# A change to a kernel

A Trainium2 kernel in raw Bass. Each change is traced through the code before it is run; then its result is given, and at the end why.

## The inputs

From the reference program:

~~~python
D_MODEL = 1024
BATCH = 1
SEQ = 256
DEPTH = 2
HEAD_DIM = 64
N_HEADS_A = 4
N_HEADS_B = 4
N_HEADS_C = 4
N_HEADS_D = 4
WA = N_HEADS_A * HEAD_DIM
WB = N_HEADS_B * HEAD_DIM
WC = N_HEADS_C * HEAD_DIM
WD = N_HEADS_D * HEAD_DIM
MIX_WIDTH = WA + WB + WC + WD
DIFF_HALF = HEAD_DIM // 2
Q_BLOCK = 128
MOBA_BLOCK = 256
MOBA_TOPK = 3
DSA_Q_RANK = 128
DSA_KV_RANK = 128
IDX_HEADS = 4
IDX_DIM = 64
DSA_TOPK_MAX = 256
T5_BUCKETS = 32
T5_MAX_DIST = 128
N_BIAS_HEADS = N_HEADS_A + N_HEADS_B + N_HEADS_D
D_FF = 2816
CONV_WIDTH = 3
EPS = 1e-6
NEG = -1e30
SPLIT_SIZES = (WA, WA, WA,
               WB, WB, WB,
               WC, WC, WC, N_HEADS_C, WC,
               DSA_Q_RANK, DSA_KV_RANK, IDX_DIM, IDX_HEADS)
IN_COLS = sum(SPLIT_SIZES)
kernel_name = "hybrid_parallel_heads_diff_moba_fox_dsa_convffn"
_drawn_inputs = setup_inputs
def setup_inputs(seed: int = 0) -> dict:
    key = jax.random.key(seed)
    ks = jax.random.split(key, 20)
    f32 = jnp.float32
    def nrm(k, shape, scale):
        return jax.random.normal(k, shape, f32) * scale
    return {
        "x": nrm(ks[0], (BATCH, SEQ, D_MODEL), 1.0),
        "c": nrm(ks[1], (BATCH, D_MODEL), 1.0),
        "w_ada": nrm(ks[2], (DEPTH, D_MODEL, 6 * D_MODEL), D_MODEL ** -0.5),
        "b_ada": nrm(ks[3], (DEPTH, 6 * D_MODEL), 0.02),
        "norm1_gain": 1.0 + nrm(ks[4], (DEPTH, D_MODEL), 0.02),
        "w_in": nrm(ks[5], (DEPTH, D_MODEL, IN_COLS), D_MODEL ** -0.5),
        "f_bias": 2.0 + nrm(ks[6], (DEPTH, N_HEADS_C), 0.5),
        "diff_lambda": nrm(ks[7], (DEPTH, 4, DIFF_HALF), 0.1),
        "diff_subln_gain": 1.0 + nrm(ks[8], (DEPTH, HEAD_DIM), 0.02),
        "w_dq_up": nrm(ks[9], (DEPTH, DSA_Q_RANK, WD), DSA_Q_RANK ** -0.5),
        "w_didx_q": nrm(ks[10], (DEPTH, DSA_Q_RANK, IDX_HEADS * IDX_DIM), DSA_Q_RANK ** -0.5),
        "w_dkv_up": nrm(ks[11], (DEPTH, DSA_KV_RANK, 2 * WD), DSA_KV_RANK ** -0.5),
        "w_out": nrm(ks[12], (DEPTH, MIX_WIDTH, D_MODEL), MIX_WIDTH ** -0.5),
        "t5_table": nrm(ks[13], (T5_BUCKETS, N_BIAS_HEADS), 0.5),
        "norm2_gain": 1.0 + nrm(ks[14], (DEPTH, D_MODEL), 0.02),
        "w_ffn_up": nrm(ks[15], (DEPTH, D_MODEL, 2 * D_FF), D_MODEL ** -0.5),
        "ffn_conv_w": nrm(ks[16], (DEPTH, CONV_WIDTH, 2 * D_FF), CONV_WIDTH ** -0.5),
        "ffn_conv_b": nrm(ks[17], (DEPTH, 2 * D_FF), 0.02),
        "w_ffn_down": nrm(ks[18], (DEPTH, D_FF, D_MODEL), D_FF ** -0.5),
        "final_gain": 1.0 + nrm(ks[19], (D_MODEL,), 0.02),
    }
def setup_inputs(seed=0):
    import zlib
    import numpy as np
    out = dict(_drawn_inputs(seed))
    spreads = {}
    factors = {'norm1_gain': 4.199,
     'diff_lambda': 3.941,
     'diff_subln_gain': 7.942,
     'norm2_gain': 2.919,
     'ffn_conv_b': 3.515,
     'final_gain': 2.887}
    for name, (base, spread) in spreads.items():
        noise = np.random.default_rng([zlib.crc32(name.encode()), seed]).standard_normal(out[name].shape)
        drawn = base * np.exp(spread * noise) if base else spread * noise
        out[name] = __import__('jax').numpy.asarray(drawn.astype(out[name].dtype))
    for name, factor in factors.items():
        out[name] = (out[name] * factor).astype(out[name].dtype)
    return out
~~~

## The kernel

This version passes the check below. Parts that the changes do not touch are left out, as marked.

~~~python
import math
from contextlib import ExitStack
import concourse.bass as bass
import numpy as np
from concourse import mybir
F32 = mybir.dt.float32
F32R = mybir.dt.float32r
ACT = mybir.ActivationFunctionType
ALU = mybir.AluOpType
AX = mybir.AxisListType
P = 128
EPS = 1e-6
BIG = 1e30
TAKEN = -3e38
D_MODEL, SEQ, DEPTH, D_FF = 1024, 256, 2, 2816
HEAD, HALF, HEADS = 64, 32, 4
GROUP = HEADS * HEAD
KT = D_MODEL // P
TT = SEQ // P
UC = 256
# ... lines 21 to 23 left out
TOPK = min(256, SEQ // 4)
REPEAT = 32
C_FC = 9 * GROUP
IN_COLS = C_FC + HEADS + GROUP + 2 * P + HEAD + HEADS
TAIL = IN_COLS - C_FC
T_GC, T_LAT = HEADS, HEADS + GROUP
T_KIDX = T_LAT + 2 * P
T_WIDX = T_KIDX + HEAD
# ... lines 32 to 34 left out
NI = len(IN_UNITS)
NO = D_MODEL // UC
PER_LAYER = NI + NO + 3 * STEPS
RAW = 3
MAPS = [(0, h, c) for h in range(4) for c in range(2)] + [(g, h, 0) for g in (1, 3, 2) for h in range(4)]
TURNS = [0, 1, 3, 2]
OUT_K = [k for g in TURNS for k in (2 * g, 2 * g + 1)]
NM = len(MAPS)
# ... lines 43 to 48 stand in the diff
SCALE = [HALF ** -0.5, HEAD ** -0.5, HEAD ** -0.5, HEAD ** -0.5]
V_BADA, V_N1, V_N2, V_CB = 0, 48, 56, 64
V_W0, V_W1 = 128, 128 + 2 * FT
V_W2, V_FIN = 256, 256 + 2 * FT
VROWS = [64 + 2 * FT, 4 * FT, 2 * FT + KT]
def bucket_rows():
    y = np.arange(384)
    dist = SEQ - 1 - y
# ... lines 57 to 61 left out
    rows = np.zeros((BUCKETS + 1, 384), np.float32)
    rows[bucket, y] = dist >= 0
    rows[BUCKETS] = dist < 0
    return rows
# ... lines 66 to 84 left out
def direct_units():
    units = [("ada", 0, u) for first in range(0, SETUP_ADA, 2) for u in pair_units(0, first)]
    for l in range(DEPTH):
        for e in layer_schedule(l):
            if e[0] == "latents":
                units.append(("dsa", l, 0))
            elif e[0] == "pair":
# ... lines 92 to 96 left out
    return units
def layer_schedule(l):
    s = []
    pairs = [("pair", l, u) for u in range(PAIR_FROM[l], PAIR_TO, 2)]
    late = list(pairs)
    gap = GAP_PAIRS.get(2 * l, [])
    choose = [("choose", r) for r in range(TOPK // 8)]
# ... lines 104 to 120 stand in the diff
        s.extend(("probs", v) for v in scored)
        values(turned)
        turned = scored
        m = at[0]
        at[0] += 2
        scored = [m // 2] if MAPS[m][0] == 0 else [m - HEADS, m + 1 - HEADS]
# ... lines 127 to 133 stand in the diff
        s.append(choose.pop(0))
    def pair():
        s.append(late[0])
    def pair_turn():
        s.append(("pair_turn",) + late.pop(0)[1:])
    if l == 0:
        s += [("unit", 0, 6, KT), ("evac", 0), ("split_hi", 3), ("unit", 1, 6, KT), ("evac", 1), ("unit", 2, 6, KT),
              ("evac", 2), ("narrow", 0), ("split_lo", 3), ("latents_norm", 0), ("split_hi", 4), ("split_lo", 4),
              ("forget", 0), ("unit", 3, 0, KT), ("evac", 3), ("latents", 0), ("split_hi", 5), ("split_lo", 5)]
    else:
# ... lines 144 to 146 left out
        s += [("split_hi", 3), ("latents_norm", 0), ("split_lo", 3), ("unit", 2, 0, 4)]
        s += [("pair_turn",) + p for p in gap[0:1]]
        s += [("unit", 2, 4, KT), ("evac", 2), ("latents", 0)]
        s += [("pair_turn",) + p for p in gap[1:2]]
        s += [("split_hi", 4), ("split_lo", 4)]
        s += [("split_hi", 5), ("split_lo", 5), ("forget", 0)]
        s += [("unit", 3, 0, KT), ("evac", 3), ("latents_up", 0)]
    def first_half(i):
        s.append(("unit", i, 0, KT // 2))
    def second_half(i):
        s.extend([("unit", i, KT // 2, KT), ("evac", i)])
    if l:
        split(6)
    first_half(4)
    if l == 0:
        s.append(("latents_up", 0))
        split(6)
    second_half(4)
    s += [("index", 0), ("index", 1), ("forget_up", 0), ("index", 2), ("index", 3)]
    split(7)
    first_half(5)
    maps()
    second_half(5)
# ... lines 170 to 229 stand in the diff
    s.append(("split_hi", NI + 2))
    s += [("probs", m) for m in scored]
    s += [("unit", NI, 0, 2), ("turn", 1), ("split_lo", NI + 2)]
    values(turned)
    s += [("unit", NI + 1, 0, 2), ("turn", 2)]
    values(scored)
    pair()
    s += [("unit", NI, 2, 4), ("unit", NI + 1, 2, 4)]
    pair_turn()
    s += [("unit", NI, 4, 6), ("turn", 3), ("unit", NI + 1, 4, 6), ("unit", NI + 2, 0, 3)]
    assert not late and not choose and at[0] == NM
    for i, k0 in ((NI, 6), (NI + 1, 6), (NI + 2, 3), (NI + 3, 0)):
        s.append(("unit", i, k0, KT))
        if i + RAW < NI + NO + 2:
            s.append(("split_hi", i + RAW))
        s.append(("resid", i - NI))
        if i + RAW < NI + NO + 2:
            s.append(("split_lo", i + RAW))
    s.append(("mean", NO - 1))
    return s
def trunk(nc, x, c, w_ada, b_ada, norm1_gain, w_in, f_bias, diff_lambda, diff_subln_gain, w_dq_up,
# ... lines 251 to 253 left out
    DSLOTS = 4
# ... lines 255 to 257 left out
    with ExitStack() as ctx:
        def sb(name, shape, dt=F32):
            return ctx.enter_context(nc.sbuf_tensor(name, shape, dt))
        def sem(name):
            return ctx.enter_context(nc.semaphore(name))
        bank = [ctx.enter_context(nc.psum_tensor(f"bank{i}", [P, 512], F32)) for i in range(8)]
# ... lines 264 to 275 left out
        v_sb = sb("v_sb", [P, 4, TT, GROUP])
        tail = sb("tail", [P, TT, TAIL])
        bias = sb("bias", [P, 3 * HEADS, SEQ])
# ... lines 279 to 281 left out
        heads_out = sb("heads_out", [P, 4, TT, GROUP])
# ... lines 283 to 292 left out
        upto = sb("upto", [P, SEQ])
# ... lines 294 to 296 left out
        lam_ex = sb("lam_ex", [P, DEPTH * 2])
        nlam = sb("nlam", [P, DEPTH])
        gain64 = sb("gain64", [P, DEPTH, HEAD])
        fb = sb("fb", [P, DEPTH, HEADS])
        tab = sb("tab", [BUCKETS + 1, 3 * HEADS])
        lat_ss = sb("lat_ss", [P, 4])
        fz = sb("fz", [P, 4, TT * HEADS])
# ... lines 304 to 309 stand in the diff
        c_rows = sb("c_rows", [KT, P])
        pair = sb("pair", [P, TT, 4, HEAD])
        half = sb("half", [P, 8])
        nrm = sb("nrm", [P, TT * HEADS])
        score = sb("score", [P, 3, P])
        toeplitz = nc.dram_tensor("toeplitz", (3 * HEADS, REPEAT, 384), F32, kind="Internal").ap()
        soft = [work[:, 384 * i:384 * i + 384].rearrange("p (b k) -> p b k", b=3) for i in range(3)]
        probT = [work[:, 1152 + 384 * i:1536 + 384 * i].rearrange("p (b q) -> p b q", b=3) for i in range(3)]
        heads_flat = heads_out[:, :, :, :].rearrange("p g t n -> p (g t n)")
        relu = [heads_flat[:, 512 + 384 * i:896 + 384 * i].rearrange("p (b k) -> p b k", b=3) for i in range(2)]
        latT = heads_flat[:, 0:512].rearrange("p (w t) -> p w t", w=2)
        narrow = work[0:NARROW, 768:768 + SEQ]
        ki_twice = work[:, 1664:1920].rearrange("p (t a d) -> p t a d", t=TT, a=2)
        latn = work[:, 1152:1664].rearrange("p (t w d) -> p t w d", t=TT, w=2)
        lf_wide = v_sb[:, 1:3, :, :].rearrange("p g t n -> p (g t n)").rearrange("p (c q) -> p c q", c=TT * HEADS)
# ... lines 325 to 327 left out
        wide = work[:, 0:KT * SEQ].rearrange("p (k t) -> p k t", k=KT)
# ... lines 329 to 331 left out
        x_tok = heads_out[:, :, :, :].rearrange("p g t n -> p (g t n)").rearrange("p (t n) -> p t n", t=TT)
        rows_in = v_sb[:, 0:3, :, :].rearrange("p g t n -> p (g t n)")[:, 0:DEPTH * 384].rearrange(
            "p (l r n) -> p l r n", l=DEPTH, r=3)
        rstd = bank[7][:, SEQ:2 * SEQ]
        final = v_sb[:, :, :, :].rearrange("p g t n -> p (g t n)").rearrange("p (k t) -> p k t", k=KT)
# ... lines 337 to 360 left out
        unit_used = sem("unit_used")
# ... lines 362 to 373 left out
        first_half = sem("first_half")
# ... lines 375 to 381 left out
        in_read = sem("in_read")
# ... lines 383 to 400 left out
        own_ready = sem("own_ready")
        low_ready = sem("low_ready")
        exp_ready = sem("exp_ready")
        t_ready = sem("t_ready")
        pt_act = sem("pt_act")
        pt_dve = sem("pt_dve")
        pv_ready = sem("pv_ready")
# ... lines 408 to 413 stand in the diff
        up_ready = sem("up_ready")
        gate_exp = sem("gate_exp")
        finT_ready = sem("finT_ready")
        down_ready = sem("down_ready")
        sub_done = sem("sub_done")
        sub_ss = sem("sub_ss")
        sub_root = sem("sub_root")
        turn_hi = sem("turn_hi")
# ... lines 422 to 430 left out
        def unit_no(l, i):
            return PER_LAYER * l + i
# ... lines 433 to 457 left out
        def turn_into(n):
            s = slice(2 * TURNS[n], 2 * TURNS[n] + 2)
            return (mlp_hi[:, :, :], mlp_lo[:, :, :]) if n == 0 else (act_hi[:, s, :], act_lo[:, s, :])
# ... lines 461 to 473 left out
        for l in range(DEPTH):
            for e in schedules[l]:
                if e[0] == "pair":
# ... lines 477 to 485 left out
        multiplied_no = {k: n for n, k in enumerate(k for k in sum_no if k not in scaled_no)}
        product_no = {}
        for e in DIRECT:
            if e[0] == "dsa" or e[1:] not in sum_no:
                product_no[e] = len(product_no)
        SC = HEADS + NM
        turn_order = []
# ... lines 493 to 499 stand in the diff
        act_frees, dve_frees, freed_by = 0, 0, []
        for n, k in enumerate(turn_order):
            if k[0] == "turn":
                freed_by.append(("lo", k[1]))
            elif n % 2 == 0:
                act_frees += 1
                freed_by.append(("act", act_frees))
            else:
                dve_frees += 1
                freed_by.append(("dve", dve_frees))
        def wait_turned(eng, l, n, slack=0):
            kind, k = freed_by[n]
            if kind == "act":
                eng.wait_ge(pt_act, act_frees * l + k)
            elif kind == "dve":
                eng.wait_ge(pt_dve, dve_frees * l + k)
            else:
                eng.wait_ge(turn_lo, 4 * l + k + 1)
        block = ctx.enter_context(nc.Block())
        @block.sync
        def _(sp):
            def rows(t, first, src, n):
                sp.dma_start(rows_in[first:first + n, :, t, :], src.rearrange("l (r n) -> r l n", n=P)).then_inc(
                    rows_sem[min(t, 1)], 16)
            def load_direct(a):
# ... lines 525 to 527 left out
                slot = direct[a % DSLOTS]
# ... lines 529 to 532 left out
                else:
                    sp.dma_start(slot[:, 0:256], w_dq_up[l]).then_inc(direct_in[a % DSLOTS], 16)
                    sp.dma_start(slot[:, 256:512], w_didx_q[l]).then_inc(direct_in[a % DSLOTS], 16)
                    sp.dma_start(slot[:, 512:1024], w_dkv_up[l]).then_inc(direct_in[a % DSLOTS], 16)
            def load_unit(l, i):
# ... lines 538 to 541 left out
                if i < NI:
                    kind, g, width = IN_UNITS[i]
                    c0 = C_FC + g if kind == "tail" else 3 * GROUP * g + GROUP * "qkv".index(kind)
                    src = w_in[l].rearrange("(k p) n -> p k n", p=P)[:, :, c0:c0 + width]
                    dst = dst[:, 0:KT * width].rearrange("p (k n) -> p k n", k=KT)
                else:
                    src = w_out[l].rearrange("(k p) n -> p k n", p=P)[:, :, (i - NI) * UC:(i - NI + 1) * UC]
                    dst = dst[:, :].rearrange("p (k n) -> p k n", k=KT)
                sp.dma_start(dst, src).then_inc(raw_in[n % RAW], 16)
            def load_mlp(l, o, what, j):
# ... lines 552 to 554 left out
                if what == "down":
                    src = w_ffn_down[l, j * UC:(j + 1) * UC, :].rearrange("(f p) n -> p f n", p=P)
                    dst = dst[:, :].rearrange("p (f n) -> p f n", f=2)
                else:
                    c0 = j * UC + (D_FF if what == "value" else 0)
                    src = w_ffn_up[l].rearrange("(k p) n -> p k n", p=P)[:, :, c0:c0 + UC]
                    dst = dst[:, :].rearrange("p (k n) -> p k n", k=KT)
                sp.dma_start(dst, src).then_inc(raw_in[n % RAW], 16)
            def load_bias():
                sp.wait_ge(toep_out, 16)
                for q in range(0, P, REPEAT):
                    sp.dma_start(bias[q:q + REPEAT, :, :],
                                 bass.AP(tensor=toeplitz.tensor, offset=P - 1 - q,
                                         ap=[[384 - 1, REPEAT], [384 * REPEAT, 3 * HEADS], [1, SEQ]])).then_inc(
# ... lines 569 to 636 left out
        def _(pool):
# ... lines 638 to 647 left out
            nc.gpsimd.affine_select(out=upto[:, :], in_=upto[:, :], compare_op=ALU.is_ge, fill=0.0, base=0,
                                    pattern=[[1, SEQ]], channel_multiplier=-1).then_inc(consts, 1)
            def ada_sum(l, u):
# ... lines 651 to 654 left out
                else:
                    pool.wait_ge(direct_in[a % DSLOTS], direct_value(a))
                    nc.gpsimd.tensor_tensor(w[:, :].rearrange("p (k n) -> p k n", k=KT),
                                            w[:, :].rearrange("p (k n) -> p k n", k=KT),
                                            cond[:, :, 0:1].to_broadcast([P, KT, UC]), ALU.mult).then_inc(pool_scaled, 1)
# ... lines 660 to 726 left out
        def _(pe):
# ... lines 728 to 828 left out
            def last_out_unit(l):
# ... lines 830 to 833 left out
                for b, c in ((3, 0), (4, 1)):
# ... lines 835 to 837 left out
                    mm.then_inc(unit_used if c else first_half, 1)
# ... lines 839 to 887 left out
            def scores(l, first):
                for part in range(2):
                    for m in (first, first + 1):
# ... lines 891 to 893 left out
                        elif part == 0:
                            pe.wait_ge(low_ready, 2 * (NM * l + m - 2) + 2)
                        if part == 0 and g < 3:
                            pe.wait_ge(in_read, NI * l + 3 * g + 5)
# ... lines 898 to 905 left out
            for l in range(DEPTH):
# ... lines 907 to 909 left out
                for e in schedules[l]:
                    st, i = e[0], e[1]
                    if st == "unit":
                        if 2 <= i < NI + 2 and (l, i) != (0, 2):
                            pe.wait_ge(in_read, NI * l + i - 1)
                        elif i >= NI + 2:
                            pe.wait_ge(low_ready, 2 * NM * (l + 1))
# ... lines 917 to 922 left out
                        if e[3] == KT:
                            mm.then_inc(unit_used, 1)
# ... lines 925 to 931 left out
                    elif st == "narrow":
                        pe.wait_ge(in_read, NI * l + 1)
# ... lines 934 to 963 left out
                    elif st == "index":
                        pe.wait_ge(up_read, 4 * l + 4)
                        for h in (i,):
# ... lines 967 to 969 left out
                            r = slice((h % 2) * HEAD, (h % 2) * HEAD + HEAD)
# ... lines 971 to 974 left out
                    elif st == "forget_up":
# ... lines 976 to 984 left out
                        for h in range(HEADS):
                            b = bank[4 + h // 2][:, (h % 2) * SEQ:(h % 2 + 1) * SEQ]
# ... lines 987 to 990 left out
                    elif st == "scores":
                        scores(l, i)
                    elif st == "probs":
                        n = turn_no[("probs", i)]
                        if n >= 2:
                            wait_turned(pe, l, n - 2)
                        else:
# ... lines 998 to 1003 stand in the diff
                            mm = pe.transpose(bank[4 + n % 2][:, b * P:(b + 1) * P], soft[first_map(i) % 3][:, b, :],
                                              ident[:, :])
                        mm.then_inc(t_ready, 1)
                    elif st == "values":
                        g, h, comp = MAPS[first_map(i)]
                        slot, quad = i % 4, i // 4
                        wait_turned(pe, l, turn_no[("probs", i)])
                        if slot == 0 and quad > 0:
                            pe.wait_ge(o_read, 4 * l + quad)
                        if g < 3:
                            pe.wait_ge(in_read, NI * l + 3 * g + 6)
                        pt = probT[i % 3]
                        o = bank[6][:, :].rearrange("p (t s d) -> p t s d", t=TT, s=4)
                        v = v_sb[:, g, :, h * HEAD:(h + 1) * HEAD]
                        pe.matmul(o[:, 0, slot, :], pt[:, 0, :], v[:, 0, :], start=True, stop=True)
# ... lines 1019 to 1028 stand in the diff
                                                  heads_out[:, TURNS[i], t, w * P:(w + 1) * P], ident[:, :])
                        mm.then_inc(t_ready, 1)
                def up_first():
                    for which, k0, k1 in [(which, k, k + 1) for k in range(KT // 2) for which in range(2)] + [
                            (0, KT // 2, KT), (1, KT // 2, KT)]:
                        mm = unit_product(l, NI + NO + which, bank[which], None if which else KT * (norm + 1), k0, k1)
                        if k1 == KT:
                            mm.then_inc(unit_used, 1)
                def up(j, which):
                    pe.wait_ge(conv_read, 2 * (STEPS * l + j - 1) + which + 1)
                    unit_product(l, NI + NO + 3 * j - 1 + which, bank[which]).then_inc(unit_used, 1)
                def down_product(j):
                    o = 3 * j + 4 if j < STEPS - 1 else 3 * STEPS - 1
                    n = unit_no(l, NI + NO + o)
# ... lines 1043 to 1046 left out
                    for ct in range(KT):
                        if j == 0 and ct == 4:
                            pe.wait_ge(mod_ready, turned[0])
                        for f in range(2):
                            s = slice(ct * P, (ct + 1) * P)
# ... lines 1052 to 1055 left out
                    mm.then_inc(unit_used, 1)
# ... lines 1057 to 1079 left out
        def _(act):
            def split_hi(n, width=UC):
                wait_raw(act, n)
                if n >= RAW:
                    act.wait_ge(unit_used, n - RAW + 1)
                nc.scalar.activation(w_hi[n % RAW][:, 0:KT * width], raw[n % RAW][:, 0:KT * width],
                                     ACT.Copy).then_inc(hi_done, 1)
# ... lines 1087 to 1092 left out
            def take_rows(l, u):
# ... lines 1094 to 1096 left out
                nc.scalar.activation(ada_row[:, :], pair_bank(l, u)[:, :], ACT.Copy).then_inc(ada_rows, 1)
            def ada_scale(l, u):
# ... lines 1099 to 1101 left out
                for k in range(KT):
                    ins = nc.scalar.activation(w[:, k * UC:(k + 1) * UC], w[:, k * UC:(k + 1) * UC], ACT.Identity,
                                               scale=cond[:, k, 0:1])
                ins.then_inc(ada_scaled, 1)
# ... lines 1106 to 1116 left out
            nc.scalar.activation(vec[:, :, 0:VROWS[0]], bank[1][:, 0:DEPTH * P].rearrange(
                "p (l r) -> p l r", l=DEPTH)[:, :, 0:VROWS[0]], ACT.Copy).then_inc(vec_in, 1)
# ... lines 1119 to 1123 left out
            for l in range(DEPTH):
                for t in (1, 2):
                    n, c0 = vector_rows(l, t), P * (2 * l + t - 1)
                    nc.scalar.activation(vec[:, l, P * t:P * t + n], bank[0][:, c0:c0 + n], ACT.Copy).then_inc(vec_in, 1)
# ... lines 1128 to 1131 left out
            nc.scalar.activation(diag[:, :], bank[4][0:3 * HEADS, 0:384], ACT.Copy, scale=-1.0).then_inc(diag_ready, 1)
# ... lines 1133 to 1137 left out
            for l in range(DEPTH):
# ... lines 1139 to 1142 left out
                for e in schedules[l]:
# ... lines 1144 to 1146 left out
                    elif st == "narrow":
                        act.wait_ge(narrow_turned, l + 1)
                        nc.scalar.activation(tail[:, :, TAIL - NARROW:TAIL], bank[6][:, 0:TT * NARROW].rearrange(
                            "p (t n) -> p t n", t=TT), ACT.Copy).then_inc(narrow_read, 1)
                    elif st == "pair" or (st == "pair_turn" and tuple(e[1:]) in GAP_BANK):
                        take_rows(e[1], e[2])
                    elif st == "evac":
                        kind, g, width = IN_UNITS[i]
                        act.wait_ge(unit_used, unit_no(l, i) + 1)
                        src = unit_bank(l, i)[:, 0:2 * width].rearrange("p (t n) -> p t n", t=2)
                        if width < P:
                            nc.scalar.activation(narrow, bank[i % 2][0:width, 0:SEQ], ACT.Copy).then_inc(in_read, 1)
                        elif kind == "tail":
                            nc.scalar.activation(tail[:, :, g:g + width], src, ACT.Copy).then_inc(in_read, 1)
                        elif kind == "v":
                            nc.scalar.activation(v_sb[:, g, :, :], src, ACT.Copy).then_inc(in_read, 1)
                        else:
                            nc.scalar.activation(qkT[:, g, "qk".index(kind), :, :], src, ACT.Copy,
                                                 scale=-SCALE[g] if kind == "q" else 1.0).then_inc(in_read, 1)
                    elif st == "latents_norm":
                        act.wait_ge(narrow_read, l + 1)
                        nc.scalar.activation(ki_twice, tail[:, :, T_KIDX:T_KIDX + HEAD].unsqueeze(2).to_broadcast(
                            [P, TT, 2, HEAD]), ACT.Copy).then_inc(ki_ready, 1)
                    elif st == "latents":
                        act.wait_ge(latT_ready, l + 1)
                        nc.scalar.activation(latT[:, :, :], bank[6][:, :].rearrange("p (w t) -> p w t", w=2),
                                             ACT.Copy).then_inc(latT_read, 1)
                        nc.scalar.activation(kiT[:, :], bank[4][:, 0:SEQ], ACT.Copy).then_inc(latT_read, 1)
                    elif st == "latents_up":
                        two = lambda b: bank[b][:, :].rearrange("p (t n) -> p t n", t=2)
                        act.wait_ge(up_ready, 3 * l + 1)
                        nc.scalar.activation(qkT[:, 3, 0, :, :], two(2), ACT.Copy, scale=-SCALE[3]).then_inc(up_read, 1)
                        act.wait_ge(up_ready, 3 * l + 2)
                        nc.scalar.activation(qiT[:, :, :], two(3), ACT.Copy,
                                             scale=HEAD ** -0.5 * HEADS ** -0.5).then_inc(up_read, 1)
                        act.wait_ge(up_ready, 3 * l + 3)
                        nc.scalar.activation(qkT[:, 3, 1, :, :], two(4), ACT.Copy).then_inc(up_read, 1)
                        wait_used(act, direct_at[("dsa", l, 0)])
                        nc.scalar.activation(v_sb[:, 3, :, :], two(5), ACT.Copy).then_inc(up_read, 1)
                    elif st == "forget":
                        act.wait_ge(fz_ready, 2 * l + 2)
                        nc.scalar.activation(fz[:, 1, :], fz[:, 1, :], ACT.Exp, scale=-1.0).then_inc(fe_ready, 1)
                        nc.scalar.activation(gate_c, gate_c, ACT.Tanh,
                                             scale=0.5).then_inc(gate_exp, 1)
# ... lines 1191 to 1199 left out
                    elif st == "forget_up":
                        act.wait_ge(cum_ready, 2 * l + 1)
                        nc.scalar.activation(ncq[:, :], bank[7][:, 128:128 + TT * HEADS], ACT.Copy,
                                             scale=-1.0).then_inc(ncq_ready, 1)
# ... lines 1204 to 1207 left out
                        for h in range(HEADS):
                            ck = bank[4 + h // 2][:, (h % 2) * SEQ:(h % 2 + 1) * SEQ]
                            nc.scalar.activation(own_bias[:, h, 0, :], ck[:, 0:P], ACT.Identity, bias=ncq[:, h:h + 1])
                            nc.scalar.activation(own_bias[:, h, 1:3, :], ck.rearrange("p (b k) -> p b k", b=2),
                                                 ACT.Identity, bias=ncq[:, HEADS + h:HEADS + h + 1]).then_inc(ck_ready, 1)
                    elif st == "softmax":
                        m = NM * l + i
                        dst = soft[i % 3]
                        for t, part in ((0, dst[:, 0, :]), (1, dst[:, 1:3, :])):
                            act.wait_ge(low_ready, 2 * m + t + 1)
                            nc.scalar.activation(part, part, ACT.Exp, bias=low[:, i % 3, t:t + 1], scale=-1.0,
                                                 accum_out=rsum[:, sum_slot(i)[0], t, sum_slot(i)[1]:sum_slot(i)[1] + 1]).then_inc(
                                exp_ready, 1)
                    elif st == "probs":
                        n = turn_no[("probs", i)]
                        if n % 2 == 0:
                            act.wait_ge(t_ready, NT * l + n + 1)
                            if i >= 3:
# ... lines 1226 to 1231 stand in the diff
                        if i:
                            act.wait_ge(unit_used, unit_no(l, NI))
                        nc.scalar.activation(turn_into(i)[0],
                                             bank[4 + n % 2][:, :].rearrange("p (w t) -> p w t", w=2),
                                             ACT.Copy).then_inc(turn_hi, 1)
                    elif st == "resid":
                        square(2 * l + 1, 2 * i)
                        square(2 * l + 1, 2 * i + 1)
                first = unit_no(l, NI + NO)
                modulated(2 * l + 1, l, 3 * KT)
                take_rows(*GAP_PAIRS[2 * l + 1][0])
                def last_tap(j, which):
                    o = which if j == 0 else 3 * j - 1 + which
                    act.wait_ge(unit_used, first + o + 1)
                    if j > 0:
                        act.wait_ge(prod_done, STEPS * l + j)
                    for f in range(2):
                        ch = which * FT + 2 * j + f
                        nc.scalar.activation(conv[:, which, f, :], bank[which][:, f * SEQ:(f + 1) * SEQ], ACT.Identity,
                                             scale=vec[:, l, V_W2 + ch:V_W2 + ch + 1],
                                             bias=vec[:, l, V_CB + ch:V_CB + ch + 1]).then_inc(tap_ready, 1)
                for j in range(STEPS):
                    if j < STEPS - 1:
                        split_hi(first + 3 * j + 2)
# ... lines 1256 to 1258 left out
                    split_hi(first + (3 * j + 3 if j < STEPS - 1 else 3 * STEPS - 1))
# ... lines 1260 to 1265 left out
                    if j > 0:
                        act.wait_ge(unit_used, first + 3 * j + 2)
                    nc.scalar.activation(mlp_hi[:, :, :], prod, ACT.Copy).then_inc(mlp_hi_ready, 1)
# ... lines 1269 to 1276 left out
            for q in range(2):
                act.wait_ge(finT_ready, 2 * q + 2)
                nc.scalar.activation(x_tok[:, 1, 512 * q:512 * q + 512], bank[2 * q + 1][:, :], ACT.Identity,
                                     scale=root[:, 1:2]).then_inc(out_part[1], 1)
        @block.vector
        def _(dve):
            count = [0]
            def own(ins):
                count[0] += 1
                ins.then_inc(dve_own, 1)
                dve.wait_ge(dve_own, count[0])
            def split_lo(n, width=UC):
# ... lines 1289 to 1295 left out
            def modulated(n, l, which, k0=0, k1=KT):
# ... lines 1297 to 1303 left out
                for k in range(k0, k1):
                    nc.vector.scalar_tensor_tensor(wide[:, k, :], xT[:, k, :], amp[:, which, k:k + 1], rstd,
                                                   ALU.mult, ALU.mult).then_inc(scaled, 1)
# ... lines 1307 to 1309 left out
            def residual(l, gate, kt, src):
                nc.vector.scalar_tensor_tensor(xT[:, kt, :], src, mod[:, l, gate * KT + kt:gate * KT + kt + 1],
                                               xT[:, kt, :], ALU.mult, ALU.add).then_inc(x_new, 1)
# ... lines 1313 to 1321 left out
            def first_mod(c):
                dve.wait_ge(ada_turned, 2 * c + 2)
                two = lambda v: v.rearrange("p (h k) -> p h k", h=2)[:, :, 2 * c:2 * c + 2]
# ... lines 1325 to 1328 left out
                nc.vector.tensor_tensor(two(mod[:, 0, 0:2 * KT]), two(mod[:, 0, 0:2 * KT]),
                                        two(vec[:, 0, V_BADA:V_BADA + 2 * KT]), ALU.add).then_inc(mod_done, 1)
# ... lines 1331 to 1370 left out
            for l in range(DEPTH):
# ... lines 1372 to 1376 left out
                for e in schedules[l]:
# ... lines 1378 to 1382 left out
                    elif st == "latents_norm":
                        dve.wait_ge(in_read, NI * l + 2)
                        dve.wait_ge(narrow_read, l + 1)
                        for t in range(TT):
                            for w in range(2):
                                src = tail[:, t, T_LAT + w * P:T_LAT + (w + 1) * P]
# ... lines 1389 to 1395 left out
                        nc.vector.reciprocal(lat_ss[:, :], lat_ss[:, :]).then_inc(lat_inv, 1)
# ... lines 1397 to 1402 left out
                    elif st == "forget":
                        dve.wait_ge(in_read, NI * l + 3)
                        own(nc.vector.tensor_tensor(fz[:, 0, :].rearrange("p (t h) -> p t h", t=TT), tail[:, :, 0:HEADS],
                                                    fb[:, l, :].unsqueeze(1).to_broadcast([P, TT, HEADS]), ALU.add))
                        nc.vector.scalar_tensor_tensor(fz[:, 1, :], fz[:, 0, :], -1.0, fz[:, 0, :], ALU.mult, ALU.max).then_inc(fz_ready, 1)
# ... lines 1408 to 1412 left out
                    elif st == "index":
                        for h in (i,):
# ... lines 1415 to 1417 left out
                            for t, b in ((0, slice(0, 1)), (1, slice(1, 3))):
                                w = tail[:, t, T_WIDX + h:T_WIDX + h + 1]
                                if h == 0:
                                    nc.vector.tensor_scalar(score[:, b, :], relu[0][:, b, :], w, None,
                                                            ALU.mult).then_inc(idx_acc, 1)
                                else:
                                    nc.vector.scalar_tensor_tensor(score[:, b, :], relu[h % 2][:, b, :], w,
                                                                   score[:, b, :], ALU.mult, ALU.add).then_inc(idx_acc, 1)
                    elif st == "choose":
                        if i == 0:
                            dve.wait_ge(score_masked, l + 1)
                        for b in (slice(0, 1), slice(1, 3)):
                            part = score[:, b, :].rearrange("p b k -> p (b k)")
                            own(nc.vector.max(top8[:, :], part))
                            own(nc.vector.match_replace(part, top8[:, :], part, TAKEN))
                        if i == TOPK // 8 - 1:
                            nc.vector.tensor_scalar(score[:, :, :], score[:, :, :], TAKEN / 2, BIG, ALU.is_gt,
                                                    ALU.mult).then_inc(chosen, 1)
                    elif st == "softmax":
# ... lines 1437 to 1447 left out
                        if i >= 3:
                            was_g, was_h, was_comp = MAPS[i - 3]
                            if was_comp:
                                dve.wait_ge(mixed, HEADS * l + was_h + 1)
                            else:
                                v = was_h if was_g == 0 else i - 3 - HEADS
                                dve.wait_ge(t_ready, NT * l + turn_no[("probs", v)] + 1)
                        s = bank[2 + i % 2][:, 0:384].rearrange("p (b k) -> p b k", b=3)
                        nc.vector.tensor_tensor_reduce(soft[i % 3][:, 0, :], s[:, 0, :], biases[0], 1.0, 3e38, ALU.add,
                                                       ALU.min, low[:, i % 3, 0:1]).then_inc(low_ready, 1)
                        nc.vector.tensor_tensor_reduce(soft[i % 3][:, 1:3, :], s[:, 1:3, :], biases[1], 1.0, 3e38,
                                                       ALU.add, ALU.min, low[:, i % 3, 1:2]).then_inc(low_ready, 1)
                    elif st == "probs":
                        n = turn_no[("probs", i)]
                        if n % 2:
                            dve.wait_ge(t_ready, NT * l + n + 1)
                            if i >= 3:
# ... lines 1465 to 1470 stand in the diff
                        dve.wait_ge(exp_ready, 2 * (NM * l + m + 1) + 2)
                        own(nc.vector.reciprocal(ratio[:, :], rsum[:, 1, :, i]))
                        own(nc.vector.scalar_tensor_tensor(ratio[:, :], ratio[:, :], nlam[:, l:l + 1], rsum[:, 0, :, i],
                                                           ALU.mult, ALU.mult))
                        nc.vector.scalar_tensor_tensor(into[:, 0, :], other[:, 0, :], ratio[:, 0:1], into[:, 0, :],
                                                       ALU.mult, ALU.add)
                        nc.vector.scalar_tensor_tensor(into[:, 1:3, :], other[:, 1:3, :], ratio[:, 1:2], into[:, 1:3, :],
                                                       ALU.mult, ALU.add).then_inc(mixed, 1)
                    elif st == "heads":
                        own(nc.vector.reciprocal(rinv[:, :, :], rsum[:, i % 2, :, :]))
                        dve.wait_ge(pv_ready, NV * l + 4 * i + 4)
                        o = bank[6][:, :].rearrange("p (t s d) -> p t s d", t=TT, s=4)
                        r = rinv[:, :, :].unsqueeze(3).to_broadcast([P, TT, 4, HEAD])
                        g = MAPS[first_map(4 * i)][0]
                        nc.vector.tensor_tensor(heads_out[:, g, :, :].rearrange("p t (s d) -> p t s d", s=4), o, r,
                                                ALU.mult).then_inc(o_read, 1)
                        if g == 0:
                            dve.wait_ge(o_read, 4 * l + i + 1)
                        elif g == 2:
# ... lines 1490 to 1498 stand in the diff
                        own(nc.vector.tensor_tensor(sq, a_heads, a_heads, ALU.mult))
                        own(nc.vector.tensor_reduce(nrm[:, :], sq, AX.X, ALU.add))
                        own(nc.vector.tensor_scalar(nrm[:, :], nrm[:, :], 1.0 / HEAD, EPS, ALU.mult, ALU.add))
                        nc.vector.reciprocal(nrm[:, :], nrm[:, :]).then_inc(sub_ss, 1)
                    elif st == "subln_end":
                        dve.wait_ge(sub_root, l + 1)
                        a_heads = heads_out[:, 0, :, :].rearrange("p t (h d) -> p (t h) d", h=HEADS)
                        own(nc.vector.tensor_tensor(a_heads, a_heads, nrm[:, :].unsqueeze(2).to_broadcast(
                            [P, TT * HEADS, HEAD]), ALU.mult))
# ... lines 1508 to 1518 stand in the diff
                            wait_mod(NA * l + PAIR_TO)
                            amplitudes(l, 1)
                        if i == NO - 1:
                            dve.wait_ge(first_half, l + 1)
                            residual(l, 2, 2 * i, out_part_of(2 * i))
                        dve.wait_ge(unit_used, unit_no(l, NI + i) + 1)
                        if i < NO - 1:
                            residual(l, 2, 2 * i, out_part_of(2 * i))
                        residual(l, 2, 2 * i + 1, out_part_of(2 * i + 1))
                first = unit_no(l, NI + NO)
                take_mean(2 * l + 1)
                modulated(2 * l + 1, l, 1)
                def taps(j, which):
                    dve.wait_ge(tap_ready, 4 * (STEPS * l + j) + 2 * which + 2)
                    for tap, lag in ((V_W1, 1), (V_W0, 2)):
                        for f in range(2):
                            ch = which * FT + 2 * j + f
                            dst = conv[:, which, f, lag:SEQ]
                            ins = nc.vector.scalar_tensor_tensor(
                                dst, bank[which][:, f * SEQ:(f + 1) * SEQ - lag], vec[:, l, tap + ch:tap + ch + 1], dst,
                                ALU.mult, ALU.add)
                            if lag == 1:
                                ins.then_inc(dve_own, 1)
# ... lines 1542 to 1544 left out
                    ins.then_inc(conv_read, 1)
                for j in range(STEPS):
# ... lines 1547 to 1557 left out
                    nc.vector.tensor_tensor(prod, silu, conv[:, 1, :, :], ALU.mult).then_inc(prod_done, 1)
# ... lines 1559 to 1568 left out
                for k in range(KT):
                    if k < KT - 1:
                        dve.wait_ge(down_ready, 4 * l + (1, 1, 2, 2, 3, 3, 4)[k])
                    else:
                        dve.wait_ge(unit_used, unit_no(l + 1, 0))
                    residual(l, 5, k, down_part(k))
                    if l + 1 == DEPTH:
                        dve.wait_ge(x_new, KT * 2 * DEPTH + k + 1)
                        nc.vector.tensor_scalar(final[:, k, :], xT[:, k, :], vec[:, 0, V_FIN + k:V_FIN + k + 1], None,
                                                ALU.mult).then_inc(fin_ready, 1)
# ... lines 1579 to 1582 left out
            for q in range(2):
                dve.wait_ge(finT_ready, 2 * q + 1)
                nc.vector.tensor_scalar(x_tok[:, 0, 512 * q:512 * q + 512], bank[2 * q][:, :], root[:, 0:1], None,
                                        ALU.mult).then_inc(out_part[0], 1)
def kernel(**inputs):
# ... lines 1588 to 1595 left out
    args = [nc.dram_tensor(n, a.shape, mybir.dt.from_np(a.dtype), kind="ExternalInput").ap() for n, a in arrays.items()]
    args.append(nc.dram_tensor("out_0", (1, SEQ, D_MODEL), F32, kind="ExternalOutput").ap())
# ... lines 1598 to 1600 left out
~~~

## The check

Each version is built for the chip and then run in the instruction-level simulator with its race detector on. The run must end, and the outputs must be finite and agree with the reference within bounds. A version can fail by a data race, a semaphore race, a deadlock, NaN or inf, wrong values, a read of memory that it has not written, or a refusal by the build. The simulator fills memory that was never written with NaN and refuses most reads of bytes that still belong to an earlier tile.

## Change 1, to the kernel above

~~~diff
--- before.py
+++ after.py
@@ -43,6 +43,9 @@
 NV = 4 * HEADS
 def first_map(v):
     return 2 * v if v < HEADS else v + HEADS
+SIDE = (1, 2)
+def side_batch(v):
+    return v // 4 in SIDE
 def sum_slot(m):
     g, h, comp = MAPS[m]
     return (comp if g == 0 else (m - HEADS) // HEADS % 2, h)
@@ -104,17 +107,22 @@
     scored, turned, unmixed = [], [], []
     at = [0]
     def values(vs):
+        if vs and side_batch(vs[0]):
+            s.append(("values_side", vs[0]))
+            if vs[0] % 4 == 2:
+                s.append(("side", vs[0] // 4))
+            if vs[0] == 4:
+                s.append(("subln_end", 0))
+            return
         for v in vs:
             s.append(("values", v))
             if v % 4 == 3:
                 s.append(("heads", v // 4))
             if v == 3:
                 s.append(("subln", 0))
-            if v == 5:
-                s.append(("subln_end", 0))
     def mix():
         if unmixed:
-            s.append(("mix", unmixed.pop()))
+            s.append(unmixed.pop())
     def maps():
         nonlocal scored, turned
         mix()
@@ -127,7 +135,9 @@
         s.append(("scores", m))
         s.extend([("softmax", m), ("softmax", m + 1)])
         if MAPS[m][0] == 0:
-            unmixed.append(m // 2)
+            unmixed.append(("mix", m // 2))
+        elif side_batch(scored[0]):
+            unmixed.append(("even", scored[0]))
     def split(i):
         s.extend([("split_hi", i), ("split_lo", i)])
     def choice():
@@ -170,60 +180,63 @@
     s.append(("split_hi", 8))
     mix()
     s.append(("split_lo", 8))
-    choice()
     first_half(6)
     maps()
+    pair()
     choice()
+    mix()
     second_half(6)
-    if l == 0:
-        pair()
+    pair_turn()
+    choice()
     s.append(("split_hi", 9))
+    maps()
     mix()
     s.append(("split_lo", 9))
     choice()
     first_half(7)
+    maps()
+    pair()
+    mix()
+    choice()
+    second_half(7)
+    pair_turn()
+    s.append(("split_hi", 10))
+    maps()
+    s.append(("split_lo", 10))
+    mix()
+    choice()
+    first_half(8)
+    if l == 0:
+        pair()
+    choice()
+    second_half(8)
     if l == 0:
         pair_turn()
+    s.append(("split_hi", 11))
     maps()
-    choice()
-    second_half(7)
-    pair()
-    s.append(("split_hi", 10))
-    mix()
-    s.append(("split_lo", 10))
-    choice()
-    first_half(8)
-    pair_turn()
-    maps()
+    s.append(("split_lo", 11))
     mix()
     choice()
     choice()
-    second_half(8)
-    s.append(("split_hi", 11))
-    maps()
+    first_half(9)
     pair()
-    s.append(("split_lo", 11))
-    choice()
-    first_half(9)
+    second_half(9)
     pair_turn()
-    maps()
-    second_half(9)
     s.append(("split_hi", NI))
     maps()
-    pair()
     s.append(("split_lo", NI))
+    mix()
     first_half(10)
-    pair_turn()
+    if l == 0:
+        pair()
     maps()
     second_half(10)
     if l == 0:
-        pair()
+        pair_turn()
     s.append(("split_hi", NI + 1))
     maps()
     s.append(("split_lo", NI + 1))
     first_half(11)
-    if l == 0:
-        pair_turn()
     maps()
     s.append(("turn", 0))
     second_half(11)
@@ -304,6 +317,7 @@
         ncq = sb("ncq", [P, TT * HEADS])
         low = sb("low", [P, 3, 2])
         ratio = sb("ratio", [P, TT])
+        even = sb("even", [P, TT, 2])
         rsum = sb("rsum", [P, 2, TT, 4])
         rinv = sb("rinv", [P, TT, 4])
         top8 = sb("top8", [P, 8])
@@ -408,6 +422,10 @@
         o_read = sem("o_read")
         group_ready = sem("group_ready")
         mixed = sem("mixed")
+        even_ready = sem("even_ready")
+        evened_dve = sem("evened_dve")
+        evened_act = sem("evened_act")
+        side_ready = sem("side_ready")
         idx_acc = sem("idx_acc")
         lat_inv = sem("lat_inv")
         ki_ready = sem("ki_ready")
@@ -493,7 +511,7 @@
         for st, i in [e[:2] for e in schedules[0]]:
             if st == "probs":
                 turn_order.append(("probs", i))
-            elif st == "turn":
+            elif st == "turn" and i not in SIDE:
                 turn_order += [("turn", i, 0)]
         NT = len(turn_order)
         turn_no = {k: n for n, k in enumerate(turn_order)}
@@ -998,6 +1016,9 @@
                             pe.wait_ge(ck_ready, HEADS * (l + 1))
                         if i < HEADS:
                             pe.wait_ge(mixed, HEADS * l + i + 1)
+                        elif side_batch(i):
+                            pe.wait_ge(evened_dve, 4 * l + i // 2 - 1)
+                            pe.wait_ge(evened_act, 4 * l + i // 2 - 1)
                         else:
                             pe.wait_ge(exp_ready, 2 * (NM * l + first_map(i)) + 2)
                         for b in range(3):
@@ -1019,10 +1040,24 @@
                         pe.matmul(o[:, 1, slot, :], pt[:, 1, :], v[:, 0, :], start=True, stop=False)
                         pe.matmul(o[:, 1, slot, :], pt[:, 2, :], v[:, 1, :], start=False, stop=True).then_inc(
                             pv_ready, 1)
-                    elif st == "turn":
+                    elif st == "values_side":
+                        g, h, _ = MAPS[first_map(i)]
+                        for v in (i, i + 1):
+                            wait_turned(pe, l, turn_no[("probs", v)])
+                        if i % 4 == 0:
+                            pe.wait_ge(o_read, 4 * l + i // 4)
+                        pe.wait_ge(in_read, NI * l + 3 * g + 6)
+                        o = bank[6][:, h // 2 * SEQ:h // 2 * SEQ + SEQ]
+                        two = [(slice(HEAD * a, HEAD * a + HEAD), probT[(i + a) % 3], v_sb[:, g, :, (h + a) * HEAD:(h + a + 1) * HEAD])
+                               for a in range(2)]
+                        for rows, pt, v in two:
+                            pe.matmul(o[rows, :], v[:, 0, :], pt[:, 0:2, :].rearrange("p b q -> p (b q)"), start=True, stop=False)
+                        for rows, pt, v in two:
+                            pe.matmul(o[rows, P:2 * P], v[:, 1, :], pt[:, 2, :], start=False, stop=True).then_inc(pv_ready, 1)
+                    elif st == "turn" and i not in SIDE:
                         n = turn_no[("turn", i, 0)]
                         wait_turned(pe, l, n - 2)
-                        pe.wait_ge(group_ready, 4 * l + i + 1)
+                        pe.wait_ge(group_ready, 2 * l + (2 if i else 1))
                         for w in range(2):
                             for t in range(TT):
                                 mm = pe.transpose(bank[4 + n % 2][:, w * SEQ + t * P:w * SEQ + (t + 1) * P],
@@ -1226,6 +1261,21 @@
                                 act.wait_ge(pv_ready, NV * l + i - 2)
                             nc.scalar.activation(probT[i % 3], bank[4][:, 0:384].rearrange("p (b q) -> p b q", b=3),
                                                  ACT.Copy).then_inc(pt_act, 1)
+                    elif st == "even":
+                        act.wait_ge(even_ready, 4 * l + i // 2 - 1)
+                        for a in range(2):
+                            part = soft[(first_map(i) + a) % 3][:, 1:3, :]
+                            ins = nc.scalar.activation(part, part, ACT.Identity, scale=even[:, 1, a:a + 1])
+                        ins.then_inc(evened_act, 1)
+                    elif st == "side":
+                        act.wait_ge(pv_ready, NV * l + 4 * i + 4)
+                        g = MAPS[first_map(4 * i)][0]
+                        nc.scalar.activation(heads_out[:, g, :, :].rearrange("p t n -> p (t n)"), bank[6][:, :],
+                                             ACT.Copy).then_inc(o_read, 1)
+                    elif st == "turn" and i in SIDE:
+                        act.wait_ge(o_read, 4 * l + i + 1)
+                        act.wait_ge(unit_used, unit_no(l, NI))
+                        nc.scalar.activation(turn_into(i)[0], heads_out[:, TURNS[i], :, :], ACT.Copy).then_inc(turn_hi, 1)
                     elif st == "turn":
                         n = turn_no[("turn", i, 0)]
                         act.wait_ge(t_ready, NT * l + n + 1)
@@ -1465,6 +1515,18 @@
                                 dve.wait_ge(pv_ready, NV * l + i - 2)
                             nc.vector.tensor_copy(probT[i % 3], bank[5][:, 0:384].rearrange("p (b q) -> p b q", b=3)).then_inc(
                                 pt_dve, 1)
+                    elif st == "even":
+                        m = first_map(i)
+                        slot, h = sum_slot(m)
+                        dve.wait_ge(exp_ready, 2 * (NM * l + m + 1) + 2)
+                        if 4 * l + i // 2 > 2:
+                            dve.wait_ge(evened_act, 4 * l + i // 2 - 2)
+                        nc.vector.reciprocal(even[:, :, :], rsum[:, slot, :, h:h + 2]).then_inc(even_ready, 1)
+                        dve.wait_ge(even_ready, 4 * l + i // 2 - 1)
+                        for a in range(2):
+                            part = soft[(m + a) % 3][:, 0, :]
+                            ins = nc.vector.tensor_scalar(part, part, even[:, 0, a:a + 1], None, ALU.mult)
+                        ins.then_inc(evened_dve, 1)
                     elif st == "mix":
                         m = 2 * i
                         into, other = soft[m % 3], soft[(m + 1) % 3]
@@ -1490,9 +1552,6 @@
                             dve.wait_ge(o_read, 4 * l + i + 1)
                             nc.vector.tensor_tensor(heads_out[:, 2, :, :], heads_out[:, 2, :, :], gate_c,
                                                     ALU.mult).then_inc(group_ready, 1)
-                        else:
-                            dve.wait_ge(o_read, 4 * l + i + 1)
-                            nc.vector.tensor_copy(rinv[:, 0, 0:1], rinv[:, 0, 0:1]).then_inc(group_ready, 1)
                     elif st == "subln":
                         a_heads = heads_out[:, 0, :, :].rearrange("p t (h d) -> p (t h) d", h=HEADS)
                         sq = pair[:, :, :, :].rearrange("p t s d -> p (t s) d")
@@ -1508,11 +1567,10 @@
                         nc.vector.tensor_tensor(a_heads, a_heads, gain64[:, l, :].unsqueeze(1).to_broadcast(
                             [P, TT * HEADS, HEAD]), ALU.mult).then_inc(group_ready, 1)
                     elif st == "turn":
-                        n = turn_no[("turn", i, 0)]
                         dve.wait_ge(turn_hi, 4 * l + i + 1)
-                        nc.vector.tensor_tensor(turn_into(i)[1],
-                                                bank[4 + n % 2][:, :].rearrange("p (w t) -> p w t", w=2),
-                                                turn_into(i)[0].bitcast(F32),
+                        src = heads_out[:, TURNS[i], :, :] if i in SIDE else bank[4 + turn_no[("turn", i, 0)] % 2][:, :].rearrange(
+                            "p (w t) -> p w t", w=2)
+                        nc.vector.tensor_tensor(turn_into(i)[1], src, turn_into(i)[0].bitcast(F32),
                                                 ALU.subtract).then_inc(turn_lo, 1)
                     elif st == "resid":
                         if i == 0:
~~~

### Trace

1. The hunks in order.
 - `SIDE`, `side_batch`: value batches 1 and 2, v = 4..11.
 - `values`: side pairs emit `values_side`, then `side` after v = 6 and v = 10. `subln_end` follows `values_side` 4.
 - `maps`: `unmixed` holds tuples and gains `("even", v)`.
 - Schedule: maps, choices, pairs and splits move.
 - `even` buffer, [P,TT,2], 16 bytes per partition.
 - Semaphores `even_ready`, `evened_dve`, `evened_act`, `side_ready`.
 - `turn_order` drops turns 1 and 2, so NT = 18.
 - PE: probs waits, `values_side` into bank 6, `group_ready` counts.
 - ACT: `even`, `side`, side `turn`.
 - DVE: `even`, no dummy `group_ready`, `turn` source.

2. Schedule totals. `maps()` runs once after `first_half(5)` and nine times in the changed part, ten in all, so `at[0]` = 20 = NM. Choices: 1 after pair #1, 2 after `pair_turn`, 3 after `split_lo` 9, 4 after the next `mix`, 5 after `split_lo` 10, 6 after `first_half(8)`, then 7 and 8. TOPK = 64 gives 8. Pairs number 5 for l = 0 and 3 for l = 1, plus one in the tail, the same as before, and each has its `pair_turn`. The assert holds.

3. Are inputs evacuated before the map pairs (#0 to #9) need them? Pair #4 (maps 8, 9; g = 1) needs `in_read` 3+5 = 8. It comes after `second_half(7)`, whose evac is the eighth. Pair #6 (g = 3) follows the last choice. Pair #8 (g = 2) needs 11 and follows evac 10. `values_side` 4 runs in pair #6 and needs `in_read` 9, given by evac 8 before pair #5. `split_hi(10)` needs `unit_used` 8, given by unit 7. `split_hi(11)` and `split_hi(NI)` likewise follow units 8 and 9. No cycle here.

4. Is every `even` emitted before its probs? Maps 8, 9 leave `("even", 4)`, popped by `mix()` after `split_lo` 10; probs 4, 5 come in pair #5. Even 6 pops after `split_lo` 11, even 8 after `split_lo` NI. Even 10 pops in the `mix()` at the start of pair #8, ahead of that pair's probs. `unmixed` never holds two entries.

5. Counts for even. `i // 2 - 1` gives 1, 2, 3, 4 for i = 4, 6, 8, 10; layer 1 adds 4. For probs 5, 5//2-1 = 1, the same pair. DVE waits `exp_ready` for both parts of map m+1, then increments `even_ready` by the reciprocal. ACT waits that, so its reread of its own Exp output follows Exp's completion. DVE also waits on `even_ready` before using the [P,1] scalar; the Trainium skill warns that VectorE's DRAIN does not make this read safe, and here the semaphore does.

6. Can the reciprocal overwrite `even` while ACT reads `even[:, 1, a]`? For i = 6, DVE waits `evened_act` 1; for layer 1, i = 4, it waits 4. Closed. DVE's own earlier scalar reads are complete by then through DVE's waits in between: `own(...)` in the choices and mixes, or a `t_ready` wait behind PE's `evened_dve` wait.

7. Values of even. `sum_slot(8)` = (1, 0); `rsum[:, 1, :, 0:2]` holds maps 8 and 9. Maps 12..15 use slot 0, 16..19 slot 1. Block 0 is query tile 0 (`even[:,0]`); blocks 1:3 are tile 1 (`even[:,1]`). That matches the Exp's `t`. Slot 0 is still read by `heads` 0 in pair #5, where `own(...reciprocal)` completes before DVE's softmax 12 in pair #6 releases the ACT write. Slot 1 is read by mix 3 before softmax 8. No overwrite.

8. Soft slots. Softmax 11 reuses map 8's slot and waits `t_ready` of probs 4. PE transposed only after both `evened` waits, so both in-place scalings are finished. DVE and ACT scale disjoint blocks.

9. Does processing values in pairs deadlock on three `probT` slots? `values_side` 4 reads slots 1 and 2. Probs 6 takes slot 0, freed by value 3. Probs 7 takes slot 1 and its copy waits `pv_ready` 5. PE's transpose for probs 7 needs the release of n = 5 and the `evened` counts that probs 6 already waited for, so PE passes on to `values_side` 4, which waits for probs 4 and 5. It then posts 5 and 6, and the copy proceeds. Probs 9 waits for probs 7's copy, which is free by then. Probs 11 waits `pv_ready` 9 in the same pattern. Each pair increments twice, so NV = 16 per layer and `4 * i + 4` hold.

10. The new matmul. `lhsT` is v [128,64], `rhs` is `pt[:, 0:2, :]` [128,256]: output is [64 features, 256 queries], from key tile 0. The second adds `v[:, 1, :]` with `pt[:, 2, :]` to columns 128:256. This is the old sum transposed. Could the second `start=True` destroy the first head's open sum? By the Trainium skill on PSUM, a start clears a bank only on the quadrants it writes; a = 0 writes partitions 0-63, a = 1 writes 64-127. Separate quadrants, so both partial sums survive. For h = 2 the clear touches bits, not the finished data in columns 0:256. Start partition 64 is a legal column position. `stop` never names columns 0:128 alone, but the skill says it has no observable effect on hardware.

11. Bank 6 and `o_read`. `heads` 0 posts 1; `values_side` 4 waits 1; `side` 1 on ACT posts 2 after `pv_ready` 8; `values_side` 8 waits 2; `side` 2 posts 3; values 12 waits 3; `heads` 3 posts 4. Two engines increment it, but each increment is chained through PE, so no mixed satisfaction. `values_side` 6 writes before any read of bank 6 begins.

12. Layout. Bank 6 holds feature w*128 + p at column w*256 + q. `side` copies 512 columns flat into group g, and the side turn copies [P,2,256] to `act_hi`, which is the w, t form that transposes gave. `TURNS[1]` = 1 and `TURNS[2]` = 3 match batches 1 and 2.

13. `heads_out[:, 1]` aliases `relu`. Is ACT's write ordered after DVE's index reads? Its `pv_ready` depends on `pt_dve` and `evened_dve`, posted by DVE later than index. Yes. In layer 1 the previous DVE turn read ended before the output units that needed `turn_lo`. `act_hi` is protected by `unit_used >= unit_no(l, NI)`, the same value the ordinary turn waits for; DVE's subtract waits `turn_hi`, which follows `o_read`.

14. Turns. In `turn_order`, turn 0 is n = 14, probs 14 n = 15, probs 15 n = 16, turn 3 n = 17. Turn 3 uses bank 5 and waits for n = 15, the DVE copy from bank 5. `group_ready` gets subln_end then the gate product, 2 per layer, waited as 2l+1 and 2l+2. The removed dummy copies fed only those counts among printed lines.

15. Pair products now sit inside an open unit, as after `first_half(6)`. `pair_bank` is left out. The tail already puts `pair()` between halves of units NI and NI+1, so the bank must tolerate open units; slot and sum numbering for direct units is also left out and cannot be settled here.

16. Weighing: no failing line was found. The riskiest new access is the interleaved accumulation in bank 6, closed by the separate quadrants of `slice(HEAD * a, HEAD * a + HEAD)`; next is ACT's read of bank 6, closed by `o_read`. The remaining doubt is the moved pairs against unprinted direct-slot code, where a stall would be the likeliest fault. The forecast is a pass.

Verdict before the run: it passes the check (chance of passing: 77 in 100).

### Result

The version deadlocked.

~~~text
DeadlockException: Deadlock detected!
simulate(): machine quiescent with 31 timeline(s) still parked — deadlock:
  core 0 I-148: parked on SemWait { wait: SyncWait { sync_type: semaphore, id: 132, ant_name: Some("direct_used"), wait_mode: sem_ge_imm, wait_value: Some(20), wait_reg: None }, receive_overhead_ns: 0 }
  core 0 I-1627: parked on SemWait { wait: SyncWait { sync_type: semaphore, id: 152, ant_name: Some("in_read"), wait_mode: sem_ge_imm, wait_value: Some(15), wait_reg: None }, receive_overhead_ns: 29 }
  core 0 I-433: parked on SemWait { wait: SyncWait { sync_type: semaphore, id: 142, ant_name: Some("squares"), wait_mode: sem_ge_imm, wait_value: Some(10), wait_reg: None }, receive_overhead_ns: 35 }
  core 0 I-7138: parked on SemWait { wait: SyncWait { sync_type: semaphore, id: 172, ant_name: Some("low_ready"), wait_mode: sem_ge_imm, wait_value: Some(33), wait_reg: None }, receive_overhead_ns: 8 }
[cut]
~~~

## Trying a fix

One parked wait is `in_read` >= 15. In `values_side`, PE waits `NI * l + 3 * g + 6` for every group. Side batch 2 starts at value 8, map 12, where g = 3, so in layer 0 it asks for 15. The layer has NI = 12 evacuations, and later ones lie behind this wait. `values_side` 8 stands before `scores` 16, so ACT's `low_ready` 33 = 2 * 16 + 1 cannot arrive. `direct_used` 20 and `squares` 10 are likely downstream; the message is cut. The change dropped the old `if g < 3`. A repair can keep the wait for g = 1 and skip it for g = 3, whose values `latents_up` writes. PE's `index` already waits for `up_read` 4l + 4, that copy included. The printed `scores` and `values` waits keep their guards.

~~~diff
--- before.py
+++ after.py
@@ -1047,5 +1047,6 @@
                         if i % 4 == 0:
                             pe.wait_ge(o_read, 4 * l + i // 4)
-                        pe.wait_ge(in_read, NI * l + 3 * g + 6)
+                        if g < 3:
+                            pe.wait_ge(in_read, NI * l + 3 * g + 6)
                         o = bank[6][:, h // 2 * SEQ:h // 2 * SEQ + SEQ]
                         two = [(slice(HEAD * a, HEAD * a + HEAD), probT[(i + a) % 3], v_sb[:, g, :, (h + a) * HEAD:(h + a + 1) * HEAD])
~~~

`values_side` 8 and 10 no longer ask for an impossible count, while 4 and 6 still wait for 9. Group 3's values are ordered by the `up_read` wait that PE passed at `index`, so no race should open. No count or space changes. The stall hid `side` 2, the side turns and the tail, and the moved pairs rest on left-out direct-slot code, so a second fault remains possible. A pass is the likelier outcome. Chance of passing: 82 in 100.

The patched version passed the check.

The run confirms the cause and the guard: the check now ends and passes, though the patched version was not run on a chip. The patch cures the fault. It keeps the wait for group 1 and drops only the wait for group 3, which could not be met, so it takes back no part of the change. That the direct and squares waits lay downstream leaned on left-out lines; the pass agrees.

## Why change 1 failed

The deciding rule is arithmetic in the code: a semaphore wait can end only if the increments that do not themselves depend on it reach its value, and PE must not wait for an evacuation of a product that it issues later. Before the change the `values` branch kept group 3 away from this wait by `if g < 3:`. A chip would hang too, since no instruction could meet the wait.

The trace in hindsight. The forecast was wrong. No step evaluated the `in_read` wait of `values_side` for i = 8. Step 3 worked out `values_side` 4 as 9 and stopped there, although its own text put g = 3 at pair #6. Step 9 ran the `probT` rotation past that wait, and step 11 wrote "`values_side` 8 waits 2" for `o_read` only; both took PE to get through the `in_read` line beside it. Step 12 even established that `TURNS[2]` is 3.

Step 3's closing "No cycle here" was therefore too wide. Step 16 placed the remaining doubt in the moved pairs, but the stall came from a printed line. The quadrant argument of step 10 agrees with the Trainium skill's page on PSUM and with the patched version, which keeps those matmuls and passes.

To carry over. When a new branch copies a wait whose value depends on a group index, evaluate it for every group that reaches the branch, compare it with the increments available before that point, and look for a guard in the original that the copy lost.
